# A change to a kernel

A Trainium2 kernel in Tile. Each change is traced through the code before it is run; then its result is given, and at the end why.

## The inputs

From the reference program:

~~~python
D_MODEL = 1024
BATCH = 1
SEQ = 512
DEPTH = 1
MEM_LEN = 256
N_HEADS_MLA = 8
QK_NOPE_DIM = 64
QK_ROPE_DIM = 32
QK_HEAD_DIM = QK_NOPE_DIM + QK_ROPE_DIM
V_HEAD_DIM = 64
Q_LORA_RANK = 3 * D_MODEL // 8
KV_LORA_RANK = D_MODEL // 4
MLA_WIDTH = N_HEADS_MLA * V_HEAD_DIM
CONV_WIDTH = D_MODEL // 2
CONV_K = 3
N_HEADS_MEM = 4
MEM_HEAD_DIM = 128
MEM_WIDTH = N_HEADS_MEM * MEM_HEAD_DIM
N_BRANCH = 3
ROPE_BASE = 10000.0
Q_BLOCK = 128
EPS = 1e-6
IN_SIZES = (Q_LORA_RANK, KV_LORA_RANK, QK_ROPE_DIM,
            CONV_WIDTH, CONV_WIDTH, CONV_WIDTH,
            MEM_WIDTH,
            MLA_WIDTH, CONV_WIDTH, MEM_WIDTH,
            N_BRANCH * D_MODEL)
IN_WIDTH = sum(IN_SIZES)
HEAD_DIM = 64
N_FOX_HEADS = 8
N_DIL_HEADS = 8
FOX_WIDTH = N_FOX_HEADS * HEAD_DIM
DIL_WIDTH = N_DIL_HEADS * HEAD_DIM
MIX_WIDTH = FOX_WIDTH + DIL_WIDTH
IN_WIDTH_2 = 3 * FOX_WIDTH + N_FOX_HEADS + 3 * DIL_WIDTH
DILATION_PATTERNS = ((128, 1), (512, 4), (2048, 16))
RMS_EPS = 1e-6
def setup_inputs(seed=0):
    out = dict(first_inputs(seed))
    for name, value in second_inputs(seed + 1).items():
        if name != "x":
            out[name + "_2"] = value
    return out
def setup_inputs(seed=0):
    import zlib
    import numpy as np
    out = dict(_drawn_inputs(seed))
    spreads = {}
    factors = {'q_norm_g': 5.464,
     'kv_norm_g': 4.503,
     'q_head_g': 5.471,
     'k_head_g': 5.435,
     'mem_norm_g': 4.305,
     'mem_q_g': 5.167,
     'mem_k_g': 5.284,
     'conv_b': 3.089,
     'norm1_g_2': 4.041,
     'b_forget_2': 50.408,
     'norm2_g_2': 2.898}
    for name, (base, spread) in spreads.items():
        noise = np.random.default_rng([zlib.crc32(name.encode()), seed]).standard_normal(out[name].shape)
        drawn = base * np.exp(spread * noise) if base else spread * noise
        out[name] = __import__('jax').numpy.asarray(drawn.astype(out[name].dtype))
    for name, factor in factors.items():
        out[name] = (out[name] * factor).astype(out[name].dtype)
    return out
~~~

## The kernel

This version passes the check below. Parts that the changes do not touch are left out, as marked.

~~~python
import math
import numpy as np
import concourse.bass as bass
import concourse.tile as tile
from concourse import mybir
# ... lines 6 to 11 stand in the diff
ALU = mybir.AluOpType
AX = mybir.AxisListType
PSUM = bass.MemoryType.PSUM
DRAM = bass.MemoryType.DRAM
S = 512
# ... lines 17 to 27 left out
_CCOLS = dict(ident=128, invf=16, iota=128, ones=128, sel=1024, causal=128, lnm=512, delta=512,
# ... lines 29 to 35 left out
def constants():
    c = np.zeros((128, NCST), np.float32)
    def put(n, v):
        c[:v.shape[0], _COFF[n]:_COFF[n] + v.shape[1]] = v
    put("ident", np.eye(128, dtype=np.float32))
    inv = np.float32(10000.0) ** (-np.arange(0, 32, 2, dtype=np.float32) / np.float32(32))
    put("invf", np.tile(inv[None].astype(np.float32), (128, 1)))
    put("iota", np.tile(np.arange(128, dtype=np.float32)[None], (128, 1)))
# ... lines 44 to 49 left out
    put("causal", np.where(np.arange(128)[None] <= p, 0.0, BIG).astype(np.float32))
    d = p - (np.arange(512)[None] - 384)
    m = ((d >= 0) & (d <= 128)).astype(int) + ((d >= 0) & (d % 4 == 0)) + ((d >= 0) & (d % 16 == 0))
    put("lnm", np.where(m > 0, np.log(np.maximum(m, 1)), BIG).astype(np.float32))
# ... lines 54 to 59 stand in the diff
class W:
    def __init__(self, ap, n, scale=None):
        self.ap, self.n, self.scale = ap, n, scale
        self.raw = self.hi = self.lo = None
def merge(main, fill):
    out = []
    cm = sum(t.cost for t in main) or 1.0
    cf = sum(t.cost for t in fill)
    done_m = done_f = 0.0
    fi = 0
    for t in main:
        out.append(t)
        done_m += t.cost
        while fi < len(fill) and done_f + fill[fi].cost / 2 <= cf * done_m / cm:
            out.append(fill[fi])
            done_f += fill[fi].cost
            fi += 1
    out.extend(fill[fi:])
    return out
class Kernel:
    RAW_AHEAD = 4
    SPLIT_AHEAD = 2
    def __init__(self, tc, pools, a):
        self.tc, self.nc, self.a = tc, tc.nc, a
        self.sb, self.ps, self.dr = pools
        self.n = 0
    def t(self, shape, dt, tag, bufs):
# ... lines 87 to 95 stand in the diff
        self.n += 1
        return self.ps.tile(shape or [128, 512], F32, name=f"{tag}_{self.n}", tag=tag,
                            bufs={"mm": 4, "tp": 2, "o": 2}[tag])
    def run(self, tasks):
        ws = [t.w for t in tasks if t.w is not None]
        loaded = split = used = 0
        for t in tasks:
            if t.w is not None:
# ... lines 104 to 108 left out
                while split < min(len(ws), used + self.SPLIT_AHEAD):
                    self.split_w(ws[split])
                    split += 1
# ... lines 112 to 116 left out
    def split_w(self, w):
        nc = self.nc
        w.hi = self.t([128, 1024], F32R, "whi", 3)
        w.lo = self.t([128, 1024], F32R, "wlo", 3)
        r, h, l = w.raw[:, :w.n], w.hi[:, :w.n], w.lo[:, :w.n]
        if w.scale is None:
            nc.scalar.activation(h, r, AF.Copy)
            nc.vector.tensor_tensor(l, r, h.bitcast(F32), op=ALU.subtract)
        else:
            nc.scalar.activation(h, r, AF.Copy, scale=w.scale)
            nc.vector.scalar_tensor_tensor(l, r, w.scale, h.bitcast(F32), op0=ALU.mult, op1=ALU.subtract)
    def split(self, hi, lo, x, scale=None):
        nc = self.nc
        if scale is None:
            nc.scalar.activation(hi, x, AF.Copy)
            nc.vector.tensor_tensor(lo, x, hi.bitcast(F32), op=ALU.subtract)
        else:
            nc.scalar.activation(hi, x, AF.Copy, scale=scale)
            nc.vector.scalar_tensor_tensor(lo, x, scale, hi.bitcast(F32), op0=ALU.mult, op1=ALU.subtract)
    def mm(self, out, wh, wl, xh, xl, start, stop):
        t = self.nc.tensor
        t.matmul(out, lhsT=wh, rhs=xh, start=start, stop=False)
        t.matmul(out, lhsT=wh, rhs=xl, start=False, stop=False)
        t.matmul(out, lhsT=wl, rhs=xh, start=False, stop=stop)
    def mtile(self, wh, wl, xh, xl, nk=8, M=128, out=None, off=0):
        ps = out if out is not None else self.psum("mm")
        wh = wh[:, off:off + nk * M].rearrange("p (k m) -> p k m", k=nk)
        wl = wl[:, off:off + nk * M].rearrange("p (k m) -> p k m", k=nk)
        for k in range(nk):
            self.mm(ps[:M], wh[:, k], wl[:, k], xh(k), xl(k), k == 0, k == nk - 1)
        return ps
    def rsqrt(self, out, v, tmp, shape_ops=None):
        nc = self.nc
        nc.scalar.activation(out, v, AF.Ln)
        nc.scalar.activation(out, out, AF.Exp, scale=-0.5)
        nc.vector.tensor_tensor(tmp, out, out, op=ALU.mult)
        nc.vector.tensor_tensor(tmp, tmp, v, op=ALU.mult)
        nc.vector.tensor_scalar(tmp, tmp, -0.5, 1.5, op0=ALU.mult, op1=ALU.add)
        nc.vector.tensor_tensor(out, out, tmp, op=ALU.mult)
    def par(self, n, i=0, k=1, rows=slice(None)):
        o = _POFF[n] + i
        return self.params[rows, o:o + k]
    def cst(self, n, rows=slice(None)):
        return self.consts[n][rows]
    def sumsq_add(self, acc, x, first):
        nc = self.nc
        if first:
            nc.scalar.activation(acc, x, AF.Square)
        else:
            q = self.b2()
            nc.scalar.activation(q, x, AF.Square)
            nc.gpsimd.tensor_tensor(acc, acc, q, op=ALU.add)
    def rstd_bc(self, acc, n):
        nc = self.nc
        ps = self.psum("o")
        nc.tensor.matmul(ps, lhsT=self.cst("ones"), rhs=acc, start=True, stop=True)
        v = self.b2()
        nc.vector.tensor_scalar(v, ps, 1.0 / n, EPS, op0=ALU.mult, op1=ALU.add)
        r, tmp = self.b2(), self.b2()
        self.rsqrt(r, v, tmp)
        return r
    def softmax_unit(self, ps, nk, scale=None, rowscale=None, bias=None, bias_op=None):
        nc = self.nc
        P = self.b2()
        st = self.t1(8)
        nm, sm, rs = st[:, 0:1], st[:, 1:2], st[:, 2:3]
        src = ps[:, :nk]
        if bias is not None:
            nc.vector.tensor_tensor_reduce(P[:, :nk], src, bias, 1.0, -3e38, bias_op, ALU.max, st[:, 3:4])
            nc.vector.tensor_scalar(nm, st[:, 3:4], -1.0, None, op0=ALU.mult)
            nc.scalar.activation(P[:, :nk], P[:, :nk], AF.Exp, bias=nm, accum_out=sm)
        else:
            nc.vector.tensor_reduce(st[:, 3:4], src, AX.X, ALU.max)
            if rowscale is not None:
                nc.vector.tensor_scalar(nm, st[:, 3:4], rowscale, -1.0, op0=ALU.mult, op1=ALU.mult)
                nc.scalar.activation(P[:, :nk], src, AF.Exp, bias=nm, scale=rowscale, accum_out=sm)
            else:
                nc.vector.tensor_scalar(nm, st[:, 3:4], -scale, None, op0=ALU.mult)
                nc.scalar.activation(P[:, :nk], src, AF.Exp, bias=nm, scale=scale, accum_out=sm)
# ... lines 196 to 198 left out
    def attention(self, nh, nkc, scores, probs, v, evac, prep=None, cost=1.5):
        nc = self.nc
        units = [(h, i) for h in range(nh) for i in range(4)]
        st = {}
        def s(j):
            h, i = units[j]
            ps = self.psum("mm")
            scores(h, i, ps)
            st["P", j] = probs(h, i, ps)
        def tr(j):
            h, i = units[j]
            P = st.pop(("P", j))
            n = nkc(i)
            tp = self.psum("tp")
            for kc in range(n):
                nc.tensor.transpose(tp[:, kc * 128:(kc + 1) * 128], P[:, kc * 128:(kc + 1) * 128],
                                    self.cst("ident"))
# ... lines 216 to 219 left out
            src = tp[:, :n * 128].rearrange("p (a b) -> p a b", a=n)
            self.split(pt[:, 0, :n, q:q + 128], pt[:, 1, :n, q:q + 128], src)
        def o(j):
# ... lines 223 to 225 left out
            pt = st.pop(("PT", h, i // 2))
            ps = self.psum("o")
            n0, n1 = nkc(i - 1), nkc(i)
            for kc in range(n1):
                c = slice(0, 256) if kc < n0 else slice(128, 256)
                vh, vl = v(h, kc)
                self.mm(ps[:, c], vh, vl, pt[:, 0, kc, c], pt[:, 1, kc, c], kc == 0, kc == n1 - 1)
            evac(h, i // 2, ps)
        tasks = []
        for j in range(len(units) + 2):
# ... lines 236 to 248 left out
            tasks.append(Task(step, None, cost))
        return tasks
def block1(K):
    nc, a = K.nc, K.a
    par, cst = K.par, K.cst
    ident = K.cst("ident")
# ... lines 255 to 257 left out
    K.params = K.sb.tile([128, NPAR], F32, name="params", tag="params", bufs=1)
# ... lines 259 to 261 left out
    for j in range(2):
        s = slice(4 * j, 4 * j + 4)
        K.split(memh[:, s], meml[:, s], memT[:, s])
# ... lines 265 to 269 left out
    def mkv(k):
        def f(wh, wl):
            if k == 0:
                for tt in range(2):
                    for n in range(2):
                        mps[tt, n] = K.psum("mm")
            for tt in range(2):
                ts = slice(tt * 128, tt * 128 + 128)
                for n in range(2):
                    ns = slice(n * 512, n * 512 + 512)
                    t = nc.tensor
                    t.matmul(mps[tt, n], lhsT=memh[:, k, ts], rhs=wh[:, ns], start=k == 0, stop=False)
                for n in range(2):
                    ns = slice(n * 512, n * 512 + 512)
                    t.matmul(mps[tt, n], lhsT=memh[:, k, ts], rhs=wl[:, ns], start=False, stop=False)
                for n in range(2):
                    ns = slice(n * 512, n * 512 + 512)
                    t.matmul(mps[tt, n], lhsT=meml[:, k, ts], rhs=wh[:, ns], start=False, stop=k == 7)
            if k == 1:
                nc.scalar.activation(msq, memT, AF.Square)
                st1["mss"] = K.psum("o")
                for tt in range(2):
                    for kk in range(8):
                        nc.tensor.matmul(st1["mss"][:, tt:tt + 1], lhsT=msq[:, kk, tt * 128:tt * 128 + 128],
                                         rhs=cst("ones")[:, 0:1], start=kk == 0, stop=kk == 7)
# ... lines 295 to 299 left out
    H = lambda k: hh[k // 4][:, k % 4]
    L = lambda k: hl[k // 4][:, k % 4]
    def xnorm():
        acc = K.b2()
        for k in range(8):
            K.sumsq_add(acc, xT[k // 4][:, k % 4], k == 0)
        r = K.rstd_bc(acc, D)
# ... lines 307 to 312 left out
        def f():
            if k < 2:
                nc.sync.dma_start(xT[k], a["xT"][:, 4 * k:4 * k + 4])
        return f
    def mkv_finish():
        v, r, tmp = K.t1(), K.t1(), K.t1()
# ... lines 319 to 321 left out
        for tt in range(2):
# ... lines 323 to 329 left out
        for tt in range(2):
# ... lines 331 to 333 left out
        for tt in range(2):
# ... lines 335 to 342 left out
    def mk_t():
        kn = st1.pop("kn")
        for h2 in range(2):
            tp = K.psum("tp", [128, 2, 256])
# ... lines 347 to 351 left out
    tasks = [Task(mkv(0), wm(0)), Task(load_x(0)), Task(load_x(1))]
# ... lines 353 to 356 left out
        def f(wh, wl):
            ps = K.mtile(wh, wl, H, L)
            if c == 0:
                store["raw"] = K.b8(F32, [128, n, 512])
                store["acc"] = K.b2()
            nc.vector.tensor_copy(store["raw"][:, c], ps)
            K.sumsq_add(store["acc"], ps, c == 0)
        return f
    def latent_norm(n, g, store):
        def f():
            r = K.rstd_bc(store["acc"], n * 128)
            store["hi"] = K.b8(F32R, [128, n, 512])
            store["lo"] = K.b8(F32R, [128, n, 512])
            for c in range(n):
                h = K.b2()
                nc.vector.scalar_tensor_tensor(h, store["raw"][:, c], par(g, c), r, op0=ALU.mult, op1=ALU.mult)
                K.split(store["hi"][:, c], store["lo"][:, c], h)
            store["raw"] = None
# ... lines 375 to 377 left out
        ps = K.mtile(wh, wl, H, L, M=32)
# ... lines 379 to 381 left out
    def kpe_t():
        tp = K.psum("tp")
        t = kp.pop("t")
        for tt in range(4):
# ... lines 386 to 393 left out
    def qmem(h):
        def f(wh, wl):
# ... lines 396 to 405 left out
            if h == 3:
                v, tmp = K.t1(), K.t1()
# ... lines 408 to 417 left out
        def f(wh, wl):
            wh = wh[:, :768].rearrange("p (k m) -> p k m", k=3)
            wl = wl[:, :768].rearrange("p (k m) -> p k m", k=3)
            for tt in range(4):
                if j == 0 and tt % 2 == 0:
                    qraw[tt // 2] = K.b8(F32, [128, 2, 768])
                ts = slice(tt * 128, tt * 128 + 128)
                ps = K.psum("mm")
                for k in range(3):
                    K.mm(ps[:, :256], ql["hi"][:, k, ts], ql["lo"][:, k, ts], wh[:, k], wl[:, k], k == 0, k == 2)
                dst = qraw[tt // 2][:, tt % 2, j * 256:j * 256 + 256]
                if tt % 2:
                    nc.scalar.activation(dst, ps[:, :256], AF.Copy)
                else:
                    nc.vector.tensor_copy(dst, ps[:, :256])
# ... lines 433 to 462 left out
        for tt in range(4):
# ... lines 464 to 479 left out
    def headnorm(raw, g):
        def f():
            ss, r, tmp = K.t1(), K.t1(), K.t1()
# ... lines 483 to 514 left out
        nc.scalar.activation(t, ps, AF.Tanh, scale=0.5)
        nc.vector.scalar_tensor_tensor(t, t, 1.0, ps, op0=ALU.add, op1=ALU.mult)
# ... lines 517 to 519 left out
        def f(wh, wl):
            gate[kind, c] = silu2(K.mtile(wh, wl, H, L))
# ... lines 522 to 528 left out
        return K.softmax_unit(ps, 256, rowscale=mq["r"][:, 4 * h + i:4 * h + i + 1])
# ... lines 530 to 541 left out
        def f(wh, wl):
            ps = K.mtile(wh, wl, H, L)
            t = K.b2()
            nc.scalar.activation(t, ps, AF.Tanh, scale=0.5, bias=K.hb[:, 8 * i + m:8 * i + m + 1])
            y["t", i, m] = t
        return Task(f, win(33 + 8 * i + m), 5.2)
    def split_o(name):
        def f():
            x = o[name]
            o[name, "hi"], o[name, "lo"] = K.b8(F32R, [128, 4, 512]), K.b8(F32R, [128, 4, 512])
            for c in range(4):
                K.split(o[name, "hi"][:, c], o[name, "lo"][:, c], x[:, c])
            o[name] = None
# ... lines 555 to 560 left out
                ps = K.mtile(wh, wl, lambda k: o[name, "hi"][:, k], lambda k: o[name, "lo"][:, k], nk=4,
                             off=mm * 512)
# ... lines 563 to 589 left out
        def f(wh, wl):
            ps = K.mtile(wh, wl, H, L)
            cv["cc"] = K.b2()
            nc.scalar.activation(cv["cc"], ps, AF.Copy)
        return Task(f, win(9 + c), 5.2)
    def conv_cu(c):
        def f(wh, wl):
            ps = K.mtile(wh, wl, H, L)
            z = K.b2(F32, [128, 514])
            nc.vector.memset(z[:, 0:1], 0.0)
            nc.vector.memset(z[:, 513:514], 0.0)
            nc.vector.tensor_tensor(z[:, 1:513], ps, cv["cc"], op=ALU.mult)
            w = K.b2()
            nc.scalar.activation(w, z[:, 1:513], AF.Identity, scale=par("convw", 4 + c), bias=par("convb", c))
            nc.vector.scalar_tensor_tensor(w, z[:, 0:512], par("convw", c), w, op0=ALU.mult, op1=ALU.add)
            nc.vector.scalar_tensor_tensor(w, z[:, 2:514], par("convw", 8 + c), w, op0=ALU.mult, op1=ALU.add)
            cv["w"] = w
        return Task(f, win(13 + c), 5.2)
    def conv_g(c):
        def f(wh, wl):
            g = silu2(K.mtile(wh, wl, H, L))
            nc.gpsimd.tensor_tensor(cv["w"], cv["w"], g, op=ALU.mult)
        return Task(f, win(25 + c), 5.2)
    def conv_cb(c):
        def f(wh, wl):
            ps = K.mtile(wh, wl, H, L)
            if c == 0:
                o["conv"] = K.b8(F32, [128, 4, 512])
            nc.vector.scalar_tensor_tensor(o["conv"][:, c], ps, 0.5, cv["w"], op0=ALU.mult, op1=ALU.mult)
# ... lines 619 to 623 left out
    def mla_prep(h):
        for nm, raw in (("q", qraw), ("k", kraw)):
            tp = K.psum("tp")
# ... lines 627 to 630 left out
            K.split(hi[:96], lo[:96], tp[:96])
            jit[nm, h] = hi, lo
    def mla_scores(h, i, ps):
        q = slice(i * 128, i * 128 + 128)
        qh, ql_ = jit["q", h]
        kh, kl = jit["k", h]
        K.mm(ps, qh[:96, q], ql_[:96, q], kh[:96], kl[:96], True, True)
        if i == 3:
            del jit["q", h], jit["k", h]
    def mla_probs(h, i, ps):
        return K.softmax_unit(ps, 512, scale=96 ** -0.5)
    def mla_v(h, kc):
        c = slice((h // 2) * 128, (h // 2) * 128 + 128)
        return vv["hi"][:, kc, c], vv["lo"][:, kc, c]
    def mla_evac(h, half, ps):
        if h == 0 and half == 0:
            o["attn"] = K.b8(F32, [128, 4, 512])
        rr = slice(64 * (h % 2), 64 * (h % 2) + 64)
        c = slice(half * 256, half * 256 + 256)
# ... lines 650 to 653 left out
    tasks += merge(mem_att, gm[1:]) if False else gm[:1] + merge(mem_att, gm[1:] + [Task(headnorm(qraw, "qh"), None, 0.01)])
    bm = branch(2, "mem")
    tasks += bm[:4] + [Task(headnorm(kraw, "kh"), None, 0.01)] + bm[4:]
    tasks += ga[:1] + merge(mla, [ga[1]] + conv[:4] + [ga[2]] + conv[4:8] + [ga[3]] + conv[8:])
    tasks += branch(1, "conv") + branch(0, "attn")
    xr = []
    def reload_x():
        for k in range(2):
            t = K.b8(F32, [128, 4, 512])
            nc.sync.dma_start(t, a["xT"][:, 4 * k:4 * k + 4])
            xr.append(t)
    K.acc1 = None
    def wout(m):
        def f(wh, wl):
            ps = K.mtile(wh, wl, lambda k: y["hi"][k // 4][:, k % 4], lambda k: y["lo"][k // 4][:, k % 4])
            x = xr[m // 4][:, m % 4]
            nc.vector.tensor_tensor(x, ps, x, op=ALU.add)
            if m == 0:
                K.acc1 = K.b2()
            K.sumsq_add(K.acc1, x, m == 0)
        return Task(f, W(a["w_out"][m], 1024))
    tasks.insert(len(tasks) - 6, Task(reload_x))
    tasks += [wout(m) for m in range(8)]
    K.x1 = xr
    return tasks
def block2(K):
    nc, a = K.nc, K.a
    par, cst = K.par, K.cst
    ident = cst("ident")
    x = K.x1
    tasks = []
    st = {}
    H = lambda k: st["hh"][k // 4][:, k % 4]
    L = lambda k: st["hl"][k // 4][:, k % 4]
    def norm():
# ... lines 689 to 691 left out
        for k in range(8):
            h = K.b2()
            nc.vector.scalar_tensor_tensor(h, x[k // 4][:, k % 4], par("n1", k), r, op0=ALU.mult, op1=ALU.mult)
            K.split(H(k), L(k), h)
    tasks.append(Task(norm))
    def forget(wh, wl):
        ps = K.mtile(wh, wl, H, L, M=8)[:8]
        b = par("bfor", 0, 1, slice(0, 8))
        m0, t, s_, u, q = [K.b2()[:8] for _ in range(5)]
        nc.vector.tensor_scalar(m0, ps, b, 0.0, op0=ALU.add, op1=ALU.min)
        nc.scalar.activation(t, ps, AF.Abs, bias=b)
        nc.scalar.activation(t, t, AF.Tanh, scale=0.5)
        nc.vector.tensor_scalar(u, t, 3.0, None, op0=ALU.add)
        nc.vector.reciprocal(s_, u)
        nc.vector.tensor_scalar(t, t, -1.0, 1.0, op0=ALU.mult, op1=ALU.add)
# ... lines 707 to 709 left out
        for d in (15, 13, 11, 9, 7, 5, 3):
            nc.vector.scalar_tensor_tensor(q, q, 1.0 / d, u, op0=ALU.add, op1=ALU.mult)
        nc.vector.scalar_tensor_tensor(q, q, 1.0, s_, op0=ALU.add, op1=ALU.mult)
        nc.vector.scalar_tensor_tensor(m0, q, -2.0, m0, op0=ALU.mult, op1=ALU.add)
        nc.vector.tensor_tensor_scan(t, cst("ones", slice(0, 8))[:, 0:1].to_broadcast([8, 512]), m0, 0.0,
                                     op0=ALU.mult, op1=ALU.add)
        ch, cl = K.b2(F32R)[:8], K.b2(F32R)[:8]
        K.split(ch, cl, t)
        st["c"] = ch, cl
    def cbcast(h4):
        def f():
            if h4 == 0:
                st["cb"] = [K.b8(F32, [128, 4, 512]) for _ in range(2)]
                sel = K.b8(F32, [128, 8, 128])
                nc.sync.dma_start(sel[:8], a["consts"][:8, _COFF["sel"]:_COFF["sel"] + 1024]
                                  .rearrange("p (a b) -> p a b", a=8))
                st["sel"] = K.b8(F32R, [128, 8, 128])
                nc.vector.tensor_copy(st["sel"][:8], sel[:8])
            ch, cl = st["c"]
            for h in range(4 * h4, 4 * h4 + 4):
                ps = K.psum("o")
                nc.tensor.matmul(ps, lhsT=st["sel"][:8, h], rhs=ch, start=True, stop=False)
                nc.tensor.matmul(ps, lhsT=st["sel"][:8, h], rhs=cl, start=False, stop=True)
                nc.scalar.activation(st["cb"][h // 4][:, h % 4], ps, AF.Copy)
            if h4 == 1:
                st["c"] = st["sel"] = None
        return Task(f, None, 0.5)
    def masks():
        for n, dt in (("causal", BF), ("ident", BF)):
# ... lines 739 to 741 left out
            st[n] = K.sb.tile([128, w], dt, name="m_" + n, tag="m_" + n, bufs=1)
            nc.vector.tensor_copy(st[n], t[:, :w])
    tasks += [Task(forget, W(a["w2_f"], 64)), Task(masks)]
    def values(j, nm):
        def f(kp):
            def g(wh, wl):
                wh_ = wh.rearrange("p (k m) -> p k m", k=2)
                wl_ = wl.rearrange("p (k m) -> p k m", k=2)
                if kp == 0:
                    st["vps"] = [K.psum("mm") for _ in range(4)]
                    st[nm, "hi"], st[nm, "lo"] = K.b8(F32R, [128, 4, 512]), K.b8(F32R, [128, 4, 512])
                for tt in range(4):
                    ts = slice(tt * 128, tt * 128 + 128)
                    for k in range(2):
                        kk = 2 * kp + k
                        K.mm(st["vps"][tt], H(kk)[:, ts], L(kk)[:, ts], wh_[:, k], wl_[:, k], kk == 0, kk == 7)
                if kp == 3:
                    for tt in range(4):
                        K.split(st[nm, "hi"][:, tt], st[nm, "lo"][:, tt], st["vps"][tt])
                    st["vps"] = None
            return g
        return [Task(f(kp), W(a["w2_tf"][j, kp], 1024)) for kp in range(4)]
    def qk_tile(m, nm, p, scale=None):
        def f(wh, wl):
            ps = K.mtile(wh, wl, H, L)
            hi, lo = K.b2(F32R), K.b2(F32R)
            K.split(hi, lo, ps, scale)
            st[nm, p] = hi, lo
        return Task(f, W(a["w2_ft"][m], 1024), 5.2)
    def v_of(nm):
        def v(h, kc):
            c = slice((h // 2) * 128, (h // 2) * 128 + 128)
            return st[nm, "hi"][:, kc, c], st[nm, "lo"][:, kc, c]
        return v
    def evac(nm):
        def f(h, half, ps):
            if h == 0 and half == 0:
                st[nm, "ohi"], st[nm, "olo"] = K.b8(F32R, [128, 4, 512]), K.b8(F32R, [128, 4, 512])
            rr = slice(64 * (h % 2), 64 * (h % 2) + 64)
            c = slice(half * 256, half * 256 + 256)
            K.split(st[nm, "ohi"][rr, h // 2, c], st[nm, "olo"][rr, h // 2, c], ps[rr, :256])
        return f
    def qk_mm(qn, kn, h, i, ps, last):
        rr = slice(64 * (h % 2), 64 * (h % 2) + 64)
        q = slice(i * 128, i * 128 + 128)
# ... lines 787 to 789 left out
        K.mm(ps[:, :nk], qh[rr, q], ql[rr, q], kh[rr, :nk], kl[rr, :nk], True, last)
        if i == 3 and h % 2:
            del st[qn, h // 2], st[kn, h // 2]
    def fox_scores(h, i, ps):
        qk_mm("fq", "fk", h, i, ps, False)
        nc.tensor.matmul(ps[:, i * 128:i * 128 + 128], lhsT=st["ident"], rhs=st["causal"], start=False, stop=True)
    def fox_probs(h, i, ps):
        nk = (i + 1) * 128
        return K.softmax_unit(ps, nk, bias=st["cb"][h // 4][:, h % 4, :nk], bias_op=ALU.subtract)
    def dil_scores(h, i, ps):
# ... lines 800 to 803 left out
        if i == 0:
            st["bias"] = K.b2()
            nc.vector.scalar_tensor_tensor(st["bias"], st["delta"], -(2.0 ** -(h + 1)), st["lnm"],
                                           op0=ALU.mult, op1=ALU.add)
        qk_mm("dq", "dk", h, i, ps, True)
    def dil_probs(h, i, ps):
        nk = (i + 1) * 128
        return K.softmax_unit(ps, nk, bias=st["bias"][:, 512 - nk:], bias_op=ALU.add)
# ... lines 812 to 818 left out
    def wout(half, m2):
        nm = ("fox", "dil")[half]
        def f(wh, wl):
            for mm in range(2):
                m = 2 * m2 + mm
                ps = K.mtile(wh, wl, lambda k: st[nm, "ohi"][:, k], lambda k: st[nm, "olo"][:, k], nk=4, off=mm * 512)
                xm = x[m // 4][:, m % 4]
                nc.vector.tensor_tensor(xm, ps, xm, op=ALU.add)
                if half == 1:
                    if m == 0:
                        K.acc2 = K.b2()
                    K.sumsq_add(K.acc2, xm, m == 0)
        return Task(f, W(a["w2_out"][half, m2], 1024), 5.2)
# ... lines 832 to 835 left out
    for p in range(4):
        tasks += merge(fox[8 * p:8 * p + 8], fills[p])
    tasks += fox[32:]
    w0 = [wout(0, m2) for m2 in range(4)]
    fills = [[dq[1], dk[1], w0[0]], [dq[2], dk[2], w0[1]], [dq[3], dk[3], w0[2]], [w0[3]]]
    for p in range(4):
        tasks += merge(dil[8 * p:8 * p + 8], fills[p])
# ... lines 843 to 848 stand in the diff
    ident = cst("ident")
    x = K.x1
# ... lines 851 to 869 stand in the diff
    def query(hp):
        def f(wh, wl):
            ps = K.mtile(wh, wl, H, L)
            hi, lo = K.b2(F32R), K.b2(F32R)
            K.split(hi, lo, ps)
            st["q", hp] = hi, lo
        return Task(f, W(a["w_q"][hp], 1024))
    def score(hp):
        def f():
            hi, lo = st.pop(("q", hp))
            ps = K.psum("mm")
            K.mm(ps, st["skh"][:, hp], st["skl"][:, hp], hi, lo, True, True)
            s = K.b2()
            nc.scalar.activation(s, ps, AF.Copy)
            st["s", hp] = s
# ... lines 885 to 899 stand in the diff
            tasks.append(query(hp))
        if 1 <= hp < 17:
# ... lines 902 to 926 stand in the diff
            cand, e = K.b2(F32, [128, 8, 50]), K.b2(F32, [128, 8, 50])
            for dst, src in ((cand, v), (e, xf)):
                o = 0
                for i0, ni, nj in GROUPS:
                    s1, s2 = src[:, 0::2, i0:i0 + ni], src[:, 1::2, 0:nj]
                    if ni == 1:
                        nc.vector.tensor_tensor(dst[:, :, o:o + nj], s2, s1.to_broadcast([128, 8, nj]), op=ALU.add)
                    elif nj == 1:
                        nc.vector.tensor_tensor(dst[:, :, o:o + ni], s1, s2.to_broadcast([128, 8, ni]), op=ALU.add)
                    else:
                        d = dst[:, :, o:o + ni * nj].rearrange("p h (i j) -> p h i j", i=ni)
                        nc.vector.tensor_tensor(d, s1[:, :, :, None].to_broadcast([128, 8, ni, nj]),
                                                s2[:, :, None, :].to_broadcast([128, 8, ni, nj]), op=ALU.add)
                    o += ni * nj
# ... lines 941 to 946 stand in the diff
            top16(st["cv", tt][:, h], st["ci", tt][:, h], st["cand", tt][:, h], 50)
        return Task(f, None, 0.7)
    def weights(tt):
        def f():
            cv, ci = st.pop(("cv", tt)), st.pop(("ci", tt))
            st.pop(("cand", tt))
            g = K.b2(F32, [128, 8, 16])
            nc.vector.tensor_tensor(g, cv, cv[:, :, 0:1].to_broadcast([128, 8, 16]), op=ALU.subtract)
            nc.scalar.activation(g, g, AF.Exp)
            s = K.t1()
            nc.vector.tensor_reduce(s[:, :8], g, AX.X, ALU.add)
            nc.vector.reciprocal(s[:, 8:16], s[:, :8])
            nc.vector.tensor_tensor(g, g, s[:, 8:16, None].to_broadcast([128, 8, 16]), op=ALU.mult)
            cif = K.b2(F32, [128, 8, 16])
            nc.vector.tensor_copy(cif, ci)
            st["g", tt], st["cif", tt] = g, cif
            st["ef", tt] = K.b2(F32, [128, 8, 16])
        return Task(f, None, 1.0)
    def pick(tt, h2):
        def f():
            cif, e = st["cif", tt], st["e", tt]
            m = K.b8(F32, [128, 2, 16, 50])
            hs = slice(2 * h2, 2 * h2 + 2)
            mf = m.rearrange("p a b c -> p (a b) c")
# ... lines 971 to 982 stand in the diff
            nc.vector.tensor_scalar(ei[:, 0], z, 7, None, op0=ALU.arith_shift_right)
            nc.vector.tensor_scalar(ei[:, 1], z, 127, None, op0=ALU.bitwise_and)
            f_ = K.b2(F32, [128, 2, 128])
            nc.vector.tensor_copy(f_, ei)
            tp = K.psum("tp")
# ... lines 988 to 1057 stand in the diff
            if t == 0:
                fetch(0)
                fetch(1)
                prep_a(0)
                prep_a(1)
                st["hh"] = st["hl"] = None
                acc.extend([K.psum("o"), K.psum("o"), K.psum("tp"), K.psum("tp")] + [K.psum("mm") for _ in range(4)])
            if t % 4 == 0 and t // 4 + 2 < 32:
                fetch(t // 4 + 2)
            if t + 2 < 128:
                prep_a(t + 2)
# ... lines 1069 to 1079 stand in the diff
            if m == 0:
                s = K.b2()
            K.sumsq_add(s, xm, m == 0)
        acc.clear()
        r = K.rstd_bc(s, D)
        for m in range(8):
            xm = x[m // 4][:, m % 4]
            o = K.b2()
            nc.vector.scalar_tensor_tensor(o, xm, par("nf", m), r, op0=ALU.mult, op1=ALU.mult)
# ... lines 1089 to 1094 stand in the diff
            tc.tile_pool(name="dr", bufs=1, space=DRAM) as dr:
        K = Kernel(tc, (sb, ps, dr), a)
        K.consts = {}
        for n in ("ident", "ones", "invf", "iota"):
            w = _CCOLS[n]
            K.consts[n] = sb.tile([128, w], F32, name="c_" + n, tag="c_" + n, bufs=1)
            nc.gpsimd.dma_start(K.consts[n], a["consts"][:, _COFF[n]:_COFF[n] + w])
# ... lines 1102 to 1110 stand in the diff
def layout(i):
    i = {k: np.asarray(v) for k, v in i.items()}
    r = {}
    r["xT"] = np.ascontiguousarray(i["x"][0].T.reshape(8, 128, 512).transpose(1, 0, 2))
# ... lines 1115 to 1117 left out
    def put(n, v):
        par[:v.shape[0], _POFF[n]:_POFF[n] + v.shape[1]] = v
# ... lines 1120 to 1151 left out
    r["w2_tf"] = np.ascontiguousarray(tf.reshape(2, 4, 2, 128, 512).transpose(0, 1, 3, 2, 4)).reshape(2, 4, 128, 1024)
    o2 = np.stack([ft(i["w_out_2"][0][512 * j:512 * j + 512], 1024) for j in range(2)])
    r["w2_out"] = np.ascontiguousarray(o2.reshape(2, 4, 2, 128, 512).transpose(0, 1, 3, 2, 4)).reshape(2, 4, 128, 1024)
# ... lines 1155 to 1160 stand in the diff
    import concourse.bacc as bacc
    from concourse.bass_utils import run_bass_kernel_spmd
    nc = bacc.Bacc("TRN2", target_bir_lowering=False, num_devices=1)
    arrays, args = {}, {}
    for name, x in layout(inputs).items():
        x = np.ascontiguousarray(x)
        arrays[f"in_{name}"] = x
        args[name] = nc.dram_tensor(f"in_{name}", x.shape, mybir.dt.from_np(x.dtype), kind="ExternalInput").ap()
    args["out"] = nc.dram_tensor("out_0", (D, S), F32, kind="ExternalOutput").ap()
# ... lines 1170 to 1173 left out
~~~

## The check

Each version is built for the chip and then run in the instruction-level simulator with its race detector on. The run must end, and the outputs must be finite and agree with the reference within bounds. A version can fail by a data race, a semaphore race, a deadlock, NaN or inf, wrong values, a read of memory that it has not written, or a refusal by the build. The simulator fills memory that was never written with NaN and refuses most reads of bytes that still belong to an earlier tile. Tile gives a tile its slot at its first write; tiles of one tag take their slots in the order in which the code first writes them, while other ready work may be reordered; a deadlock over slots is found when the kernel is built.

## Change 1, to the kernel above

~~~diff
--- before.py
+++ after.py
@@ -6,6 +6,7 @@
 F32 = mybir.dt.float32
 F32R = mybir.dt.float32r
 BF = mybir.dt.bfloat16
+F16 = mybir.dt.float16
 I32 = mybir.dt.int32
 U32 = mybir.dt.uint32
 AF = mybir.ActivationFunctionType
@@ -54,6 +55,8 @@
     put("delta", np.maximum(d, 0).astype(np.float32))
     put("iota50", np.tile(np.arange(50, dtype=np.float32)[None], (128, 1)))
     return c
+NB8 = 16
+NB2 = 15
 class Task:
     def __init__(self, fn, w=None, cost=1.0):
         self.fn, self.w, self.cost = fn, w, cost
@@ -87,9 +90,9 @@
         self.n += 1
         return self.sb.tile(shape, dt, name=f"{tag}_{self.n}", tag=tag, bufs=bufs)
     def b8(self, dt=F32, shape=None):
-        return self.t(shape or [128, 2048], dt, "b8", 16)
+        return self.t(shape or [128, 2048], dt, "b8", NB8)
     def b2(self, dt=F32, shape=None):
-        return self.t(shape or [128, 512], dt, "b2", 15)
+        return self.t(shape or [128, 512], dt, "b2", NB2)
     def t1(self, n=32, dt=F32):
         return self.t([128, n], dt, "t1", 24)
     def psum(self, tag, shape=None):
@@ -843,6 +846,8 @@
     tasks += dil[32:]
     tasks += [wout(1, m2) for m2 in range(4)]
     return tasks
+NG = 128
+ND = S - NG
 def peer(K):
     nc, a = K.nc, K.a
     par, cst = K.par, K.cst
@@ -851,19 +856,28 @@
     st = {}
     H = lambda k: st["hh"][k // 4][:, k % 4]
     L = lambda k: st["hl"][k // 4][:, k % 4]
-    hdram = K.dr.tile([32, 128, 2048], F32, name="hdram")
-    gdram = K.dr.tile([32, 128, 2048], F32, name="gdram")
+    HD = lambda k: H(k)[:, NG:]
+    LD = lambda k: L(k)[:, NG:]
+    hdram = K.dr.tile([32, 128, 4 * ND], F32, name="hdram")
+    gdram = K.dr.tile([ND // 16, 128, 2048], F32, name="gdram")
     tasks = []
     def norm():
         r = K.rstd_bc(K.acc2, D)
         st["hh"] = [K.b8(F32R, [128, 4, 512]) for _ in range(2)]
         st["hl"] = [K.b8(F32R, [128, 4, 512]) for _ in range(2)]
+        st["xy"] = K.b8(F32, [128, 2, 1024])
+        sk = K.b8(F32, [128, 16, 128])
+        nc.sync.dma_start(sk, a["subk"])
         for k in range(8):
             h = K.b2()
             nc.vector.scalar_tensor_tensor(h, x[k // 4][:, k % 4], par("n2", k), r, op0=ALU.mult, op1=ALU.mult)
             K.split(H(k), L(k), h)
-        sk = K.b8(F32, [128, 16, 128])
-        nc.sync.dma_start(sk, a["subk"])
+            if k % 4 == 0:
+                tp = K.psum("tp")
+            nc.tensor.transpose(tp[:, (k % 4) * 128:(k % 4) * 128 + 128], h[:, :NG], ident)
+            if k % 4 == 3:
+                nc.scalar.activation(st["xy"][:, 0, (k // 4) * 512:(k // 4) * 512 + 512], tp, AF.Copy)
+        nc.gpsimd.memset(st["xy"][:, 1], 0.0)
         st["skh"], st["skl"] = K.b8(F32R, [128, 16, 128]), K.b8(F32R, [128, 16, 128])
         K.split(st["skh"], st["skl"], sk)
     tasks.append(Task(norm))
@@ -885,15 +899,24 @@
             if hp == 15:
                 st["skh"] = st["skl"] = None
         return Task(f)
+    def top16(vals, idx, s, n):
+        tmp = K.t([128, 128], F32, "tk", 2)[:, :n]
+        nc.vector.max(vals[:, 0:8], s)
+        nc.vector.max_index(idx[:, 0:8], vals[:, 0:8], s)
+        nc.vector.match_replace(tmp, vals[:, 0:8], s, -3e38)
+        nc.vector.max(vals[:, 8:16], tmp)
+        nc.vector.max_index(idx[:, 8:16], vals[:, 8:16], tmp)
     def score_t(hp):
         def f():
             s = st.pop(("s", hp))
             tp = K.psum("tp")
             for tt in range(4):
                 nc.tensor.transpose(tp[:, tt * 128:tt * 128 + 128], s[:, tt * 128:tt * 128 + 128], ident)
-            if hp % 4 == 0:
-                st["sc", hp // 4] = K.b8(F32, [128, 4, 512])
-            nc.scalar.activation(st["sc", hp // 4][:, hp % 4], tp, AF.Copy)
+            if hp == 0:
+                vi = K.b8(F32, [128, 2, 4, 16, 16])
+                st["vi"] = vi[:, 0], vi[:, 1].bitcast(U32)
+            for tt in range(4):
+                top16(st["vi"][0][:, tt, hp], st["vi"][1][:, tt, hp], tp[:, tt * 128:tt * 128 + 128], 128)
         return Task(f)
     for hp in range(18):
         if hp < 16:
@@ -902,25 +925,10 @@
             tasks.append(score(hp - 1))
         if hp >= 2:
             tasks.append(score_t(hp - 2))
-    def top16(vals, idx, s, n):
-        tmp = K.t([128, 128], F32, "tk", 2)[:, :n]
-        nc.vector.max(vals[:, 0:8], s)
-        nc.vector.max_index(idx[:, 0:8], vals[:, 0:8], s)
-        nc.vector.match_replace(tmp, vals[:, 0:8], s, -3e38)
-        nc.vector.max(vals[:, 8:16], tmp)
-        nc.vector.max_index(idx[:, 8:16], vals[:, 8:16], tmp)
     GROUPS = [(0, 1, 16), (1, 1, 8), (2, 1, 5), (3, 1, 4), (4, 1, 3), (5, 3, 2), (8, 8, 1)]
-    def halves(tt, hp):
-        def f():
-            if hp == 0:
-                st["v", tt] = K.b2(F32, [128, 16, 16])
-                st["i", tt] = K.b2(U32, [128, 16, 16])
-            s = st["sc", hp // 4][:, hp % 4, tt * 128:tt * 128 + 128]
-            top16(st["v", tt][:, hp], st["i", tt][:, hp], s, 128)
-        return Task(f, None, 1.1)
     def pairs(tt):
         def f():
-            v, ix = st.pop(("v", tt)), st.pop(("i", tt))
+            v, ix = st["vi"][0][:, tt], st["vi"][1][:, tt]
             xf = K.b2(F32, [128, 16, 16])
             nc.vector.tensor_copy(xf, ix)
             nc.vector.tensor_scalar(xf[:, 0::2], xf[:, 0::2], 128.0, None, op0=ALU.mult)
@@ -941,6 +949,8 @@
             st["cand", tt], st["e", tt] = cand, e
             st["cv", tt] = K.b2(F32, [128, 8, 16])
             st["ci", tt] = K.b2(U32, [128, 8, 16])
+            if tt == 3:
+                st["vi"] = None
         return Task(f, None, 3.5)
     def best(tt, h):
         def f():
@@ -971,12 +981,24 @@
             nc.vector.tensor_tensor(mf, cif[:, hs].rearrange("p a b -> p (a b)")[:, :, None].to_broadcast([128, 32, 50]),
                                     st["iota50"][:, None, :].to_broadcast([128, 32, 50]), op=ALU.is_equal)
             nc.gpsimd.tensor_tensor(m, m, e[:, hs, None, :].to_broadcast([128, 2, 16, 50]), op=ALU.mult)
-            nc.vector.tensor_reduce(st["ef", tt][:, hs].rearrange("p a b -> p (a b)"), mf, AX.X, ALU.add)
+            st["m", tt, h2] = mf
+        return Task(f, None, 1.8)
+    def pick2(tt, h2):
+        def f():
+            nc.vector.tensor_reduce(st["ef", tt][:, 2 * h2:2 * h2 + 2].rearrange("p a b -> p (a b)"),
+                                    st.pop(("m", tt, h2)), AX.X, ALU.add)
         return Task(f, None, 1.8)
     def index_t(tt):
         def f():
             ef, g = st.pop(("ef", tt)), st.pop(("g", tt))
             st.pop(("e", tt)), st.pop(("cif", tt))
+            if tt == 0:
+                st["eidx"] = K.sb.tile([128, 128], I32, name="eidx", tag="eidx", bufs=1)
+                st["gg0"] = K.sb.tile([128, 128], F32, name="gg0", tag="gg0", bufs=1)
+                st["hg"] = K.sb.tile([128, 128], F32, name="hg", tag="hg", bufs=1)
+                nc.vector.tensor_copy(st["eidx"], ef.rearrange("p a b -> p (a b)"))
+                nc.vector.tensor_copy(st["gg0"], g.rearrange("p a b -> p (a b)"))
+                return
             ei = K.b2(I32, [128, 2, 128])
             z = K.b2(I32, [128, 128])
             nc.vector.tensor_copy(z, ef.rearrange("p a b -> p (a b)"))
@@ -988,70 +1010,132 @@
             nc.tensor.transpose(tp[:, 0:128], f_[:, 0], ident)
             nc.tensor.transpose(tp[:, 128:256], f_[:, 1], ident)
             nc.tensor.transpose(tp[:, 256:384], g.rearrange("p a b -> p (a b)"), ident)
-            ig = K.b2(F32, [128, 3, 128])
-            nc.scalar.activation(ig, tp[:, :384].rearrange("p (a b) -> p a b", a=3), AF.Copy)
-            st["ig", tt] = ig
-        return Task(f, None, 1.0)
+            ig = K.b2(F16, [128, 2, 128])
+            nc.scalar.activation(ig, tp[:, :256].rearrange("p (a b) -> p a b", a=2), AF.Copy)
+            gs = K.b2(F32, [128, 3, 128])
+            g16 = K.b2(F16, [128, 128])
+            nc.scalar.activation(gs[:, 0], tp[:, 256:384], AF.Copy, scale=4096.0)
+            nc.vector.tensor_copy(g16, gs[:, 0])
+            nc.vector.tensor_copy(gs[:, 1], g16)
+            nc.vector.tensor_tensor(gs[:, 2], gs[:, 0], gs[:, 1], op=ALU.subtract)
+            st["ig", tt] = ig, gs
+        return Task(f, None, 1.5)
     def gbuild(c4):
         def f():
             c0 = 4 * c4
-            ig = st["ig", c0 // 128]
+            ig, gs = st["ig", c0 // 128]
             if c0 % 16 == 0:
                 st["gs"] = K.b8(F32, [128, 128, 16])
-            o2, o1 = K.b2(F32, [128, 4, 128]), K.b2(F32, [128, 4, 128])
+            o1, o2 = K.b2(F16, [128, 4, 128]), K.b2(F16, [128, 4, 128])
+            og = K.b2(F16, [128, 4, 2, 128])
+            cc = c0 % 128
+            for j, o in ((0, o1), (1, o2)):
+                nc.vector.tensor_tensor(o, K.iota16[:, None, :].to_broadcast([128, 4, 128]),
+                                        ig[:, j, cc:cc + 4, None].to_broadcast([128, 4, 128]), op=ALU.is_equal)
             tp = K.psum("tp")
             for c in range(4):
-                cc = (c0 + c) % 128
-                nc.vector.tensor_scalar(o1[:, c], cst("iota"), ig[:, 0, cc:cc + 1], ig[:, 2, cc:cc + 1],
-                                        op0=ALU.is_equal, op1=ALU.mult)
-                nc.vector.tensor_scalar(o2[:, c], cst("iota"), ig[:, 1, cc:cc + 1], None, op0=ALU.is_equal)
-                nc.tensor.matmul(tp[:, c * 128:c * 128 + 128], lhsT=o2[:, c], rhs=o1[:, c], start=True, stop=True)
+                for j in range(2):
+                    nc.scalar.activation(og[:, c, j], o1[:, c], AF.Copy, scale=gs[:, 1 + j, cc + c:cc + c + 1])
+                t = tp[:, c * 128:c * 128 + 128]
+                nc.tensor.matmul(t, lhsT=o2[:, c], rhs=og[:, c, 0], start=True, stop=False)
+                nc.tensor.matmul(t, lhsT=o2[:, c], rhs=og[:, c, 1], start=False, stop=True)
             q = c0 % 16
             nc.scalar.activation(st["gs"][:, :, q:q + 4].rearrange("p i c -> p c i"),
-                                 tp.rearrange("p (c i) -> p c i", c=4), AF.Copy)
+                                 tp.rearrange("p (c i) -> p c i", c=4), AF.Copy, scale=1.0 / 4096)
             if q == 12:
-                nc.gpsimd.dma_start(gdram[c0 // 16], st["gs"].rearrange("p i c -> p (i c)"))
+                nc.gpsimd.dma_start(gdram[(c0 - NG) // 16], st["gs"].rearrange("p i c -> p (i c)"))
                 st["gs"] = None
-        return Task(f, None, 2.0)
+        return Task(f, None, 1.4)
     def load_iota50():
         st["iota50"] = K.sb.tile([128, 50], F32, name="iota50", tag="iota50", bufs=1)
         nc.sync.dma_start(st["iota50"], a["consts"][:, _COFF["iota50"]:_COFF["iota50"] + 50])
-    side = [Task(load_iota50, None, 0.01)]
-    for tt in range(4):
-        side += [halves(tt, hp) for hp in range(16)] + [pairs(tt)] + [best(tt, h) for h in range(8)]
-        side += [weights(tt)] + [pick(tt, h2) for h2 in range(4)] + [index_t(tt)]
-        side += [gbuild(c4) for c4 in range(32 * tt, 32 * tt + 32)]
+        K.iota16 = K.sb.tile([128, 128], F16, name="iota16", tag="iota16", bufs=1)
+        nc.vector.tensor_copy(K.iota16, cst("iota"))
+    def select(tt):
+        r = [pairs(tt)] + [best(tt, h) for h in range(8)] + [weights(tt), pick(tt, 0)]
+        for h2 in range(4):
+            if h2 < 3:
+                r.append(pick(tt, h2 + 1))
+            r.append(pick2(tt, h2))
+        return r + [index_t(tt)]
+    AHEAD = 2
+    def g_dma(n):
+        kind, s = seq[n]
+        if n % 2 == 0:
+            st["ug"] = K.b8(F32, [128, 2, 1024])
+        t = st["ug"][:, n % 2]
+        nc.gpsimd.indirect_dma_start(
+            out=t, out_offset=None, in_=a["peer_un" if kind == "u" else "peer_v"],
+            in_offset=bass.IndirectOffsetOnAxis(ap=st["eidx"][:, s:s + 1], axis=0))
+        st[kind, s] = t
+    QG = 32
+    seq = []
+    for q in range(128 // QG + 1):
+        us = [("u", QG * q + j) for j in range(QG)] if q < 128 // QG else []
+        vs = [("v", QG * (q - 1) + j) for j in range(QG)] if q else []
+        if us and vs:
+            seq += [z for p in zip(vs, us) for z in p]
+        else:
+            seq += us + vs
+    def gstep(n):
+        def f():
+            if n == 0:
+                for m in range(AHEAD):
+                    g_dma(m)
+            if n + AHEAD < len(seq):
+                g_dma(n + AHEAD)
+            kind, s = seq[n]
+            t = st.pop((kind, s))
+            if kind == "u":
+                nc.vector.tensor_tensor_reduce(t, t, st["xy"][:, 0], 1.0, 0.0, ALU.mult, ALU.add, st["hg"][:, s:s + 1])
+                if s % QG == QG - 1:
+                    c = slice(s - QG + 1, s + 1)
+                    nc.scalar.activation(st["hg"][:, c], st["hg"][:, c], AF.Gelu)
+                    nc.vector.tensor_tensor(st["gg0"][:, c], st["gg0"][:, c], st["hg"][:, c], op=ALU.mult)
+            else:
+                nc.vector.scalar_tensor_tensor(st["xy"][:, 1], t, st["gg0"][:, s:s + 1], st["xy"][:, 1],
+                                               op0=ALU.mult, op1=ALU.add)
+        return Task(f, None, 1.25)
+    gsteps = [gstep(n) for n in range(256)]
     def hid(t):
         def f(wh, wl):
-            ps = K.mtile(wh, wl, H, L)
+            ps = K.psum("mm")
+            K.mtile(wh, wl, HD, LD, out=ps[:, :ND])
             if t % 4 == 0:
-                st["ho"] = K.b8(F32, [128, 4, 512])
-            nc.scalar.activation(st["ho"][:, t % 4], ps, AF.Gelu)
+                st["ho"] = K.b8(F32, [128, 4, ND])
+            nc.scalar.activation(st["ho"][:, t % 4], ps[:, :ND], AF.Gelu)
             if t % 4 == 3:
                 nc.gpsimd.dma_start(hdram[t // 4], st["ho"].rearrange("p a b -> p (a b)"))
                 st["ho"] = None
-        return Task(f, W(a["peer_u"][t], 1024), 5.2)
+        return Task(f, W(a["peer_u"][t], 1024), 3.9)
+    side = [Task(load_iota50, None, 0.01)] + select(0)
+    rest = []
+    for tt in range(1, 4):
+        rest += select(tt) + [gbuild(c4) for c4 in range(32 * tt, 32 * tt + 32)]
+    N1 = 64
+    side += merge(rest, gsteps[:N1])
     tasks += merge([hid(t) for t in range(128)], side)
     def fetch(b):
-        h = K.b8(F32, [128, 4, 512])
-        nc.gpsimd.dma_start(h.rearrange("p a b -> p (a b)"), hdram[b])
+        h = K.b8(F32, [128, 4, ND])
+        nc.sync.dma_start(h.rearrange("p a b -> p (a b)"), hdram[b])
         st["h", b] = h
         if b % 2 == 0:
             for j in range(2):
-                g = K.b8(F32, [128, 16, 128])
-                nc.gpsimd.dma_start(g, gdram[16 * j:16 * j + 16, :, (b // 2) * 128:(b // 2) * 128 + 128]
-                                    .rearrange("c p f -> p c f"))
+                g = K.b8(F32, [128, ND // 32, 128])
+                nc.sync.dma_start(g, gdram[ND // 32 * j:ND // 32 * (j + 1), :, (b // 2) * 128:(b // 2) * 128 + 128]
+                                  .rearrange("c p f -> p c f"))
                 st["gg", b // 2, j] = g
     def prep_a(t):
         A = K.b2()
         h = st["h", t // 4][:, t % 4]
+        n = ND // 2
         for j in range(2):
             g = st["gg", t // 8, j][:, :, (t % 8) * 16:(t % 8) * 16 + 16]
-            nc.gpsimd.tensor_tensor(A[:, 256 * j:256 * j + 256].rearrange("p (a b) -> p a b", a=16),
-                                    h[:, 256 * j:256 * j + 256].rearrange("p (a b) -> p a b", a=16), g, op=ALU.mult)
+            nc.vector.tensor_tensor(A[:, n * j:n * j + n].rearrange("p (a b) -> p a b", b=16),
+                                    h[:, n * j:n * j + n].rearrange("p (a b) -> p a b", b=16), g, op=ALU.mult)
         hi, lo = K.b2(F32R), K.b2(F32R)
-        K.split(hi, lo, A)
-        st["a", t] = hi, lo
+        K.split(hi[:, :ND], lo[:, :ND], A[:, :ND])
+        st["a", t] = hi[:, :ND], lo[:, :ND]
     acc = []
     def out_tile(t):
         def f(wh, wl):
@@ -1069,11 +1153,13 @@
             hi, lo = st.pop(("a", t))
             for d in range(8):
                 c = slice(d * 128, d * 128 + 128)
-                K.mm(acc[d], wh[:, c], wl[:, c], hi, lo, t == 0, t == 127)
-        return Task(f, W(a["peer_v"][t * 128:(t + 1) * 128, :], 1024))
-    tasks += [out_tile(t) for t in range(128)]
+                K.mm(acc[d][:, NG:], wh[:, c], wl[:, c], hi, lo, t == 0, t == 127)
+        return Task(f, W(a["peer_v"][t * 128:(t + 1) * 128, :], 1024), 3.9)
+    tasks += merge([out_tile(t) for t in range(128)], gsteps[N1:])
     def final():
         s = None
+        for m in range(8):
+            nc.tensor.transpose(acc[m][:, :NG], st["xy"][:, 1, m * 128:m * 128 + 128], ident)
         for m in range(8):
             xm = x[m // 4][:, m % 4]
             nc.vector.tensor_tensor(xm, acc[m], xm, op=ALU.add)
@@ -1089,6 +1175,7 @@
             nc.sync.dma_start(a["out"][m * 128:(m + 1) * 128, :], o)
     tasks.append(Task(final))
     return tasks
+STAGES = 3
 def kernel_body(tc, **a):
     nc = tc.nc
     with tc.tile_pool(name="sb", bufs=1) as sb, tc.tile_pool(name="ps", bufs=1, space=PSUM) as ps, \
@@ -1102,9 +1189,14 @@
         tasks = block1(K)
         K.hb = sb.tile([128, 24], F32, name="hb", tag="hb", bufs=1)
         nc.vector.tensor_scalar(K.hb, K.par("bgate", 0, 24), 0.5, None, op0=ALU.mult)
-        tasks += block2(K)
-        tasks += peer(K)
+        if STAGES > 1:
+            tasks += block2(K)
+        if STAGES > 2:
+            tasks += peer(K)
         K.run(tasks)
+        if STAGES < 3:
+            for m in range(8):
+                nc.gpsimd.dma_start(a["out"][m * 128:(m + 1) * 128, :], K.x1[m // 4][:, m % 4])
 def ft(w, cols):
     k = w.shape[0] // 128
     return np.ascontiguousarray(w.reshape(k, 128, cols // 128, 128).transpose(2, 1, 0, 3)).reshape(cols // 128, 128, k * 128)
@@ -1155,6 +1247,7 @@
     r["w_q"] = ft(i["peer_wq_2"][0], 2048)
     r["subk"] = np.ascontiguousarray(i["peer_subkeys_2"][0].reshape(16, 128, 128).transpose(2, 0, 1))
     r["peer_u"] = ft(i["peer_u_2"][0].T, 16384)
+    r["peer_un"] = i["peer_u_2"][0]
     r["peer_v"] = i["peer_v_2"][0]
     return r
 def kernel(**inputs):
~~~

### Trace

1. Diff in order.
   - An F16 dtype is added, and the b8/b2 counts become names still equal to 16 and 15.
   - `NG`=128 and `ND`=384 split the tokens. The DRAM tiles become `hdram` [32,128,1536] and `gdram` [24,128,2048].
   - `norm` adds `xy` (b8), transposes into tag tp, and a memset.
   - `score_t` runs `top16` straight from PSUM into `vi` (b8); the `sc` tiles and `halves` go.
   - `pick` is split in two. `index_t(0)` keeps `eidx`, `gg0` and `hg`. `index_t(1..3)` makes an F16 `ig` and a `gs` with a high and a low part.
   - `gbuild` goes to F16. Gather steps `gstep` are added.
   - `hid`, `fetch`, `prep_a` and `out_tile` shrink to 384 columns.
   - `final` transposes `xy[:,1]` into `acc`. `STAGES`=3, and `layout` gains `peer_un`.

2. `xy` half 0. At k=0 tp gets its slot and h[:, :128] goes to columns 0..127. At k=3 columns 384..511 are filled and the copy writes `xy[:,0,0:512]`. k=4..7 fill 512..1023. Row = token, column = feature k*128+p, which is the column order of a `peer_un` row. Half 1 is zeroed before any accumulation reads it. Both halves have a writer.

3. Is `top16` on PSUM legal? `max`, `max_index` and `match_replace` run on VectorE with `tp` as the only stream from PSUM; `vals` and `tmp` are in SBUF. The PSUM page of the Trainium skill allows one PSUM tensor input, and the find/replace pairs are outside even that count. Outputs go to SBUF. The loop covers tt=0..3 for each hp 0..15, so `vi[0]` and `vi[1]` (4*16*16 = 1024 words each) are written in full. `pairs` reads the index half under its U32 view and converts it. `vi` is dropped only at tt==3. Closed.

4. Expert numbers. `ef` is 128*i1+i2, at most 16383, exact in fp32, so the copy to I32 is exact. Column s of `eidx` and of `gg0` is the same flattened (head, rank), 128 columns. A gather of 128 rows of 1024 floats fills one half of a [128,2,1024] tile. `peer_un` reaches `args` through the loop over `layout`.

5. Order of the gather steps. `seq`: q=0 gives u0..u31. q=1 gives v0,u32,...,v31,u63, and likewise q=2,3. q=4 gives v96..v127. Length 32+3*64+32=256, the range used. At n=0, `g_dma(0)` and `(1)` fill one tile and `g_dma(2)` opens a second; n=1 fills its other half. A middle trip n=33: seq[33] is u32, and `g_dma(35)` writes the odd half of the tile opened at n=32. n=255: no further issue.
   Does v0 read a gate before the Gelu? u31 is at n=31, where Gelu and the product write `gg0[:,0:32]`; v0 is n=32. Closed by `if s % QG == QG - 1`. At the split N1=64, two gathers are already in `st` and n=64 pops one. The key tuples ("u",s) and ("v",s) meet no live key, since the old ("v",tt) is gone.

6. Does any gather start before `eidx` exists? `side` holds all of `select(0)`, ending in `index_t(0)`, before the merged `rest` and gsteps; Tile orders the DMA after the copy through the tile's accesses. `iota16` is written in the first side task.

7. `pick`/`pick2`. The list runs pick0, pick1, pick2_0, pick 2, pick2_1, pick3, pick2_2, pick2_3: at most two `m` tiles alive, and all eight heads of `ef` are reduced before `index_t`.

8. F16 gates. `gs[:,0]`=4096*g, at most 4096, inside F16. `gs[:,1]` is its F16 rounding and `gs[:,2]` the remainder, rounded again in `og`. `o1`, `o2` are zeros and ones; indices to 127 are exact. Two matmuls per c, start then accumulate. The next c's start clears the bits of the bank, as the PSUM page of the Trainium skill states, not the data, and the former group is finished. The copy scales by 1/4096. Gate error is far below F16's single rounding. Values hold.

9. Shapes in DRAM. c4 starts at 32: index (128-128)/16=0; the last write is c0=508, q=12, index 23. Fetch j=0 reads 0..11, j=1 reads 12..23: g is [128,12,128]. `prep_a` uses n=192=12*16 for both sides. h columns 0..383 are tokens 128..511, matching `HD`. The write by the gpsimd queue and the read by the sync queue are different queues; the DRAM tiles are tracked, so Tile places the wait.

10. PSUM in the out phase. `acc` takes o2+tp2+mm4=8 banks; the merged gsteps use none, and all selecting and `gbuild` tasks lie in the former merge. In `final`, each transpose writes columns 0..127 of a bank whose group in 128..511 stopped at t=127. Only bits are cleared and 128..511 keep their data; the add then reads 512 written columns. Both are TensorE in order, then VectorE after a tracked wait. `acc.clear()` precedes the request of "o".

11. Slots, b8. Hid phase: hh2, hl2, x2, xy1, vi1, ho1, gs1, m2, ug2 = 14 of 16. Out phase at t=0 before hh/hl go: x2, xy1, hh/hl4, h2, g2, ug2=13. Later h3, g4, ug2, xy1, x2=12. No cycle.
    b2: index_t holds ef, g, ei, z, f_, ig, gs, g16=8. `st["ig",tt]` is never popped; even if the reference held the slot, three pairs give 6. With `a` of three tiles (6), A (1) and `acc2` that is 14 of 15. Other kept b2 tiles sit partly in left-out lines. By Tile's release after the last access the pairs free themselves. Closed by that, with a remainder of doubt.

12. Space. New SBUF: 512*3+256=1792 bytes per partition. The total cannot be formed, since the raw-weight buffers and parameter width are left out. Growth is small.

13. No fault followed from a step. The riskiest new accesses are the `final` transposes beside the finished sums, closed by the writes being in disjoint columns after the stop, and the lagged gate read, closed by QG. Remaining doubt is SBUF space and held b2 slots. A pass is forecast.

Verdict before the run: it passes the check (chance of passing: 77 in 100).

### Result

The version passed the check.

## Why change 1 passed

A near version deadlocked:

~~~text
DeadlockException: Deadlock detected!
Tile b8_182_937 (needed by I-948, InstTensorTensor from kernel.py::135) is waiting for a slot of tag 'b8' of pool 'sb' (bufs=14); all of that tag's slots are held by b8_10_88, b8_11_89, b8_12_90, b8_132_663, b8_133_664, b8_140_704, b8_141_705, b8_152_760, b8_155_783, b8_180_935, b8_181_936, b8_7_85, b8_8_86, b8_9_87.
Tile mm_191_989 (needed by I-990, InstMatmult from kernel.py::141) is waiting for a slot of tag 'mm' of pool 'ps' (bufs=4); all of that tag's slots are held by mm_183_938, mm_184_949, mm_186_961, mm_187_972.
[cut]
~~~

From that version to this one:

~~~diff
--- before.py
+++ after.py
@@ -56,5 +56,5 @@
     put("iota50", np.tile(np.arange(50, dtype=np.float32)[None], (128, 1)))
     return c
-NB8 = 14
+NB8 = 16
 NB2 = 15
 class Task:
@@ -914,5 +914,6 @@
                 nc.tensor.transpose(tp[:, tt * 128:tt * 128 + 128], s[:, tt * 128:tt * 128 + 128], ident)
             if hp == 0:
-                st["vi"] = K.b8(F32, [128, 4, 16, 16]), K.b8(U32, [128, 4, 16, 16])
+                vi = K.b8(F32, [128, 2, 4, 16, 16])
+                st["vi"] = vi[:, 0], vi[:, 1].bitcast(U32)
             for tt in range(4):
                 top16(st["vi"][0][:, tt, hp], st["vi"][1][:, tt, hp], tp[:, tt * 128:tt * 128 + 128], 128)
@@ -1058,7 +1059,10 @@
             r.append(pick2(tt, h2))
         return r + [index_t(tt)]
-    AHEAD = 3
-    def g_dma(kind, s):
-        t = K.t([128, 1024], F32, "ug", 4)
+    AHEAD = 2
+    def g_dma(n):
+        kind, s = seq[n]
+        if n % 2 == 0:
+            st["ug"] = K.b8(F32, [128, 2, 1024])
+        t = st["ug"][:, n % 2]
         nc.gpsimd.indirect_dma_start(
             out=t, out_offset=None, in_=a["peer_un" if kind == "u" else "peer_v"],
@@ -1078,7 +1082,7 @@
             if n == 0:
                 for m in range(AHEAD):
-                    g_dma(*seq[m])
+                    g_dma(m)
             if n + AHEAD < len(seq):
-                g_dma(*seq[n + AHEAD])
+                g_dma(n + AHEAD)
             kind, s = seq[n]
             t = st.pop((kind, s))
@@ -1128,5 +1132,5 @@
         for j in range(2):
             g = st["gg", t // 8, j][:, :, (t % 8) * 16:(t % 8) * 16 + 16]
-            nc.gpsimd.tensor_tensor(A[:, n * j:n * j + n].rearrange("p (a b) -> p a b", b=16),
+            nc.vector.tensor_tensor(A[:, n * j:n * j + n].rearrange("p (a b) -> p a b", b=16),
                                     h[:, n * j:n * j + n].rearrange("p (a b) -> p a b", b=16), g, op=ALU.mult)
         hi, lo = K.b2(F32R), K.b2(F32R)
~~~

The tightest place is tag b8. The near version had `NB8 = 14`, and its message shows all 14 slots held while `b8_182_937` waits for a first write by an InstTensorTensor. The second waiter is `mm_191_989`.

The low counters (182, and holders such as b8_7 to b8_11) point to block1, before any gather or hidden task. Counted through the printed lines, kernel.py line 135 is the `tensor_tensor` of `split` without a scale, so the waiting write is its `lo` output. It is not from `latent_norm`, which requests a b2 tile right after its `lo`, while the next tile here is `mm_183_938`; the caller is likely among the left-out lines. Which block1 tiles the holders are stands partly in left-out lines. The mm wait is likely a consequence.

`NB8 = 16` keeps the count that block1 had in the earlier passing kernel. The cut to 14 probably made room for `K.t([128, 1024], F32, "ug", 4)`: 4 × 4 KiB equals two b8 slots of 8 KiB. This version instead takes each pair of gathers from `K.b8(F32, [128, 2, 1024])`.

The peer phase must then fit the gathers inside 16. By the trace's count it peaks near 14 in the hidden phase and 13 at the first output tile. The rule is from the message: a tile whose tag has no free slot waits, and here the build finds a cycle.

The trace in hindsight. The forecast was right. Step 11 came nearest the deciding point: its b8 sums recount to 14, 13 and 12, within 16. It counted only the peer phase, though; the near version broke earlier, at a tile numbered 182, and the trace rested block1 on nothing but step 1's remark that the counts are "still equal to 16 and 15". Steps 11 and 12 left doubts on b2 slots and SBUF space because of left-out lines; the pass settles both for the build. Step 5's gate lag and step 10's disjoint columns are borne out by the simulator pass only; the chip was not run.

To carry over. When a change adds tiles by shrinking or sharing an existing tag's slot count, recount that tag's live tiles in every phase that uses it, including earlier phases that the new code does not touch.
